# A change to a kernel

A Trainium2 kernel in raw Bass. Each change is traced through the code before it is run; then its result is given, and at the end why.

## The inputs

From the reference program:

~~~python
D_MODEL = 1024
BATCH = 1
SEQ = 128
DEPTH = 2
DEC_BATCH = 1
DEC_SEQ = 128
PAST_LEN = 128
GRID_W = 64
N_EVEN = (DEPTH + 1) // 2
N_ODD = DEPTH // 2
N_MOD = 6
EPS = 1e-6
H_A = 4
DH_A = 64
W_A = H_A * 2 * DH_A
Q_BLOCK = 128
ROPE_BASE = 10000.0
AXIS_FREQS = DH_A // 4
H_B = 4
DK_B = 128
DV_B = 128
W_B = H_B * DV_B
CONV_K = 5
DELTA_CHUNK = 64
IN_EVEN = 3 * W_A + 4 * W_B + 4 * H_B
W_C = D_MODEL
C_GROUPS = 4
C_CHUNK = 128
N_GROUPS = 4
E_PER_GROUP = 8
N_EXPERTS = N_GROUPS * E_PER_GROUP
TOP_K = 2
D_EXPERT = 256
kernel_name = "hybrid_diff_deltanet_gmlp_hmoe_prefix_step"
_drawn_inputs = setup_inputs
def setup_inputs(seed: int = 0) -> dict:
    key = jax.random.key(seed)
    ks = iter(jax.random.split(key, 40))
    nrm = lambda shape, s: jax.random.normal(next(ks), shape, jnp.float32) * s
    gain = lambda shape: 1.0 + nrm(shape, 0.1)
    d = D_MODEL
    return {
        "x_prompt": nrm((BATCH, SEQ, d), 1.0),
        "x_sample": nrm((DEC_BATCH, DEC_SEQ, d), 1.0),
        "cache_k": nrm((DEC_BATCH, N_EVEN, PAST_LEN, H_A, 2 * DH_A), 1.0),
        "cache_v": nrm((DEC_BATCH, N_EVEN, PAST_LEN, H_A, 2 * DH_A), 1.0),
        "state_fwd": nrm((DEC_BATCH, N_EVEN, H_B, DK_B, DV_B), 0.1),
        "state_bwd": nrm((DEC_BATCH, N_EVEN, H_B, DK_B, DV_B), 0.1),
        "c": nrm((DEC_BATCH, d), 1.0),
        "c_ctx": nrm((d,), 1.0),
        "norm_mix": gain((DEPTH, d)),
        "norm_ffn": gain((DEPTH, d)),
        "w_mod": nrm((DEPTH, d, N_MOD * d), d ** -0.5),
        "b_mod": nrm((DEPTH, N_MOD * d), 0.02),
        "w_in_even": nrm((N_EVEN, d, IN_EVEN), d ** -0.5),
        "conv_w": nrm((N_EVEN, CONV_K, 3 * W_B), CONV_K ** -0.5),
        "a_log": jnp.log(jax.random.uniform(next(ks), (N_EVEN, 2, H_B), jnp.float32, 1.0, 16.0)),
        "dt_bias": jnp.log(jnp.expm1(jax.random.uniform(next(ks), (N_EVEN, 2, H_B), jnp.float32, 0.001, 0.1))),
        "delta_norm": gain((N_EVEN, DV_B)),
        "lam_q": nrm((N_EVEN, 2, DH_A), 0.1),
        "lam_k": nrm((N_EVEN, 2, DH_A), 0.1),
        "subln": gain((N_EVEN, 2 * DH_A)),
        "w_out_even": nrm((N_EVEN, W_A + W_B, d), (W_A + W_B) ** -0.5),
        "w_in_odd": nrm((N_ODD, d, 2 * W_C), d ** -0.5),
        "sgu_ln_g": gain((N_ODD, W_C)),
        "sgu_ln_b": nrm((N_ODD, W_C), 0.02),
        "w_spatial": nrm((N_ODD, C_GROUPS, C_CHUNK, C_CHUNK), C_CHUNK ** -0.5),
        "b_spatial": 1.0 + nrm((N_ODD, C_GROUPS, C_CHUNK), 0.1),
        "w_out_odd": nrm((N_ODD, W_C, d), W_C ** -0.5),
        "w_router_group": nrm((DEPTH, d, N_GROUPS), d ** -0.5),
        "b_router_group": nrm((DEPTH, N_GROUPS), 0.01),
        "w_router_expert": nrm((DEPTH, d, N_EXPERTS), d ** -0.5),
        "b_router_expert": nrm((DEPTH, N_EXPERTS), 0.01),
        "w_exp_gate": nrm((DEPTH, N_EXPERTS, d, D_EXPERT), d ** -0.5),
        "w_exp_up": nrm((DEPTH, N_EXPERTS, d, D_EXPERT), d ** -0.5),
        "w_exp_down": nrm((DEPTH, N_EXPERTS, D_EXPERT, d), D_EXPERT ** -0.5),
        "final_norm": gain((d,)),
    }
def setup_inputs(seed=0):
    import zlib
    import numpy as np
    out = dict(_drawn_inputs(seed))
    spreads = {}
    factors = {'b_router_group': 4.215, 'sgu_ln_b': 2.808, 'b_router_expert': 2.669}
    for name, (base, spread) in spreads.items():
        noise = np.random.default_rng([zlib.crc32(name.encode()), seed]).standard_normal(out[name].shape)
        drawn = base * np.exp(spread * noise) if base else spread * noise
        out[name] = jnp.asarray(drawn.astype(out[name].dtype))
    for name, factor in factors.items():
        out[name] = (out[name] * factor).astype(out[name].dtype)
    return out
~~~

## The kernel

This version passes the check below. Parts that the changes do not touch are left out, as marked.

~~~python
import numpy as np
from contextlib import ExitStack
import concourse.bass as bass
from concourse import mybir
F32 = mybir.dt.float32
I32 = mybir.dt.int32
ALU = mybir.AluOpType
ACT = mybir.ActivationFunctionType
AX = mybir.AxisListType
P = 128
D = 1024
KT = D // P
NB = 2
T = NB * P
DEPTH = 2
N_MOD = 6
MT = N_MOD * KT
EPS = 1e-6
H = 4
DH = 64
WA = H * P
LAM_INIT = 0.8 - 0.6
CONV_K = 5
# ... lines 24 to 28 left out
PAIRS = NE // 2
LEVELS = 7
RING = 6
# ... lines 32 to 37 stand in the diff
C_SIN = C_COS + DH
# ... lines 39 to 43 left out
NC_COLS = C_LEV + 2 * LEVELS * P
# ... lines 45 to 49 left out
V_CONV = V_FIN + KT
V_DN = V_CONV + CONV_K * 3 * H
V_SUB = V_DN + 1
NV = V_SUB + 1
# ... lines 54 to 82 left out
class Semaphores:
    def __init__(self, sem):
# ... lines 85 to 93 left out
        self.a_fin = sem("a_fin")
        self.a_gelu = sem("a_gelu")
        self.a_gv = sem("a_gv")
        self.a_h = sem("a_h")
        self.a_hr = sem("a_hr")
        self.a_kd = sem("a_kd")
        self.a_l2 = sem("a_l2")
        self.a_lnr = sem("a_lnr")
        self.a_lx = sem("a_lx")
        self.a_mrow = sem("a_mrow")
        self.a_ors = sem("a_ors")
        self.a_osq = sem("a_osq")
# ... lines 106 to 109 left out
        self.a_rstd = sem("a_rstd")
        self.a_silu = sem("a_silu")
        self.a_silu_c = sem("a_silu_c")
        self.a_sq = sem("a_sq")
        self.a_sqc = sem("a_sqc")
        self.a_sqv = sem("a_sqv")
        self.a_st = sem("a_st")
        self.a_vn = sem("a_vn")
# ... lines 118 to 123 stand in the diff
        self.ld_levels = sem("ld_levels")
        self.ld_odd = sem("ld_odd")
        self.ld_router = sem("ld_router")
        self.ld_small = sem("ld_small")
        self.ld_state = sem("ld_state")
# ... lines 129 to 141 left out
        self.stored = sem("stored")
# ... lines 143 to 150 left out
        self.t_hr = sem("t_hr")
# ... lines 152 to 154 left out
        self.t_last = sem("t_last")
        self.t_ld = sem("t_ld")
        self.t_lg = sem("t_lg")
        self.t_lx = sem("t_lx")
        self.t_mod = sem("t_mod")
        self.t_ms = sem("t_ms")
        self.t_mx = sem("t_mx")
        self.t_o = sem("t_o")
# ... lines 163 to 169 left out
        self.t_u = sem("t_u")
        self.t_v = sem("t_v")
        self.t_vec = sem("t_vec")
        self.t_vn = sem("t_vn")
        self.t_wo = sem("t_wo")
        self.t_ws = sem("t_ws")
        self.t_x = sem("t_x")
        self.used = sem("used")
        self.v_a = sem("v_a")
# ... lines 179 to 181 left out
        self.v_cen = sem("v_cen")
        self.v_chain = sem("v_chain")
# ... lines 184 to 188 left out
        self.v_fin = sem("v_fin")
# ... lines 190 to 192 left out
        self.v_h = sem("v_h")
        self.v_hr = sem("v_hr")
        self.v_kd = sem("v_kd")
        self.v_l2 = sem("v_l2")
        self.v_last = sem("v_last")
# ... lines 198 to 200 left out
        self.v_mix = sem("v_mix")
        self.v_mixed = sem("v_mixed")
# ... lines 203 to 211 left out
        self.v_x = sem("v_x")
        self.v_xn = sem("v_xn")
        self.v_xt = sem("v_xt")
        self.v_y = sem("v_y")
# ... lines 216 to 223 left out
def build(nc, I, O):
    ctx = ExitStack()
    with ctx:
        def sem(name):
            return ctx.enter_context(nc.semaphore(name))
        S = Semaphores(sem)
# ... lines 230 to 234 left out
        xT = sb("xT", [P, KT, NB, P])
        hT = sb("hT", [P, KT, NB, P])
        const = sb("const", [P, NC_COLS])
        cols = sb("cols", [P, NV])
        condT = sb("condT", [P, NB, KT])
        modT = sb("modT", [P, DEPTH * MT, NB])
        mulA = sb("mulA", [P, 2 * DEPTH, KT, NB])
        rstd = sb("rstd", [P, T])
# ... lines 243 to 247 left out
        route_i = sb("route_i", [1, DEPTH, 16], I32)
# ... lines 249 to 254 stand in the diff
        epsc = const[:, C_EPS:C_EPS + 1]
        onec = const[:, C_EPS + 1:C_EPS + 2]
        def level(d, lev):
            o = C_LEV + (d * LEVELS + lev) * P
            return const[:, o:o + P]
        def part(at, shape):
            n = int(np.prod(shape))
            v = scratch[:, at:at + n]
            if len(shape) == 2:
                v = v.rearrange("p (a b) -> p a b", b=shape[1])
            elif len(shape) == 3:
                v = v.rearrange("p (a b c) -> p a b c", b=shape[1], c=shape[2])
            elif len(shape) == 4:
                v = v.rearrange("p (a b c d) -> p a b c d", b=shape[1], c=shape[2], d=shape[3])
            return v
        def bcast_mid(v, n):
            return v.unsqueeze(1).to_broadcast([P, n, v.shape[1]])
        def bcast_last(v, n):
            return v.unsqueeze(2).to_broadcast([P, v.shape[1], n])
        bank = [psum[:, b, :] for b in range(8)]
        def heads(v):
            return v.rearrange("p (h n) -> p h n", h=H)
# ... lines 277 to 292 left out
        sqx = part(E0 + 11872, (KT, T))
        osq = [part(E0 + 8288 + t * 2 * WA, (WA,)) for t in range(NB)]
        ors = [part(E0 + 8288 + t * 2 * WA + WA, (WA,)) for t in range(NB)]
        g_Lt = [part(E0 + g * 3072, (WA,)) for g in range(4)]
# ... lines 297 to 299 left out
        g_X = [part(E0 + g * 3072 + 2048, (WA,)) for g in range(4)]
        g_B = [part(E0 + g * 3072 + 2560, (WA,)) for g in range(4)]
        g_q = [None, None, part(E0 + 12288, (WA,)), part(E0 + 12800, (WA,))]
        S0 = hT[:, H:2 * H, :, :].rearrange("p h t n -> p (h t n)").rearrange("p (d x) -> p d x", d=2)
        uT = part(0, (KT, T))
        vtk = part(2048, (NB, D))
        sqo = part(4096, (KT, T))
        vsq = part(6144, (D,))
        lng = part(14200, (D,))
# ... lines 309 to 315 stand in the diff
        sg = part(3328, (FE,))
# ... lines 317 to 322 left out
        sqm = part(6400, (KT, T))
# ... lines 324 to 344 left out
        yrow = part(12000, (NB, D))
        sqf = part(14100, (KT, T))
# ... lines 347 to 365 left out
        lns = small[:, 466:468]
        lnr = small[:, 468:470]
# ... lines 368 to 379 left out
        for j in range(2):
# ... lines 381 to 387 stand in the diff
        moe_at.append(len(stream))
        stream += [("moe", 1)] * (3 * PAIRS)
        index = {s: n for n, s in enumerate(stream) if s[0] != "moe"}
# ... lines 391 to 396 left out
        def slot_kn(s):
            return ring[:, s, :].rearrange("p (k n) -> p k n", k=KT)
        def chunk_full(eng, name):
            c = index[name]
            eng.wait_ge(full[c % RING], 32 * (c // RING + 1))
            return c % RING
        block = ctx.enter_context(nc.Block())
        @block.sync
        def _(sp):
# ... lines 406 to 456 left out
            while c < len(stream):
# ... lines 458 to 470 left out
                dst = slot_kn(s)
# ... lines 472 to 482 stand in the diff
            def used(ins):
                ins.then_inc(S.used, 1)
# ... lines 485 to 489 left out
            for b in range(4):
                t, kh = b // 2, b % 2
# ... lines 492 to 513 left out
            pe.wait_ge(S.g_set, 1)
            mm(bank[7], zeros[:, 512:640], zeros[:, 0:512], start=True, stop=True)
            pe.wait_ge(S.a_silu_c, 1)
            for j in range(4):
# ... lines 518 to 535 stand in the diff
                used(last)
# ... lines 537 to 575 left out
            def scores(t):
                pe.wait_ge(S.a_at, 5)
                for hh in range(2 * H):
                    h, half = hh // 2, hh % 2
# ... lines 580 to 647 left out
            def kh(h, t):
                return convT[:, H + h, t, :]
# ... lines 650 to 684 left out
            for lev in range(1, LEVELS):
                for pair in range(2):
# ... lines 687 to 697 left out
                    for g in gs:
# ... lines 699 to 702 left out
                        for h in range(H):
                            q = slice(h * P, (h + 1) * P)
                            if lev < LEVELS - 1:
                                mm(bank[b + 1][:, q], g_DT[g][:, q], g_X[g][:, q], start=True, stop=True)
                            last = mm(bank[b + 2][:, q], g_X[g][:, q], g_DT[g][:, q], start=True, stop=True)
                        last.then_inc(S.t_ld, 1)
                if lev < 5:
# ... lines 710 to 721 stand in the diff
                pe.wait_ge(S.v_r, g + 1)
# ... lines 723 to 727 left out
            for t in range(NB):
                pe.wait_ge(S.a_vn, 2 * t + 2)
                for h in range(H):
                    q = slice(h * P, (h + 1) * P)
                    terms = []
                    for d in range(2):
# ... lines 734 to 740 stand in the diff
                if t == 0:
                    for g in range(2):
                        pe.wait_ge(S.v_kd, g + 1)
                        for h in range(H):
# ... lines 745 to 787 stand in the diff
                    if t == 1:
                        mm(bank[0][:, NE:2 * NE], ones, msk[:, 0, :], start=False, stop=True)
# ... lines 790 to 823 left out
            def moe_experts(l):
                n0 = l * PAIRS
# ... lines 826 to 831 stand in the diff
# ... lines 832 to 859 left out
            def moe_further(l):
# ... lines 861 to 885 left out
                mm(bank[0][:, 0:16], zeros[:, 512:640], zeros[:, 0:16], start=True, stop=True).then_inc(S.t_fin, 1)
            moe(0)
# ... lines 888 to 895 stand in the diff
                for m in range(4):
                    b = 2 * j + m // 2
                    for k in range(KT):
                        last = mm(bank[b][:, (m % 2) * T:(m % 2 + 1) * T], w[:, k, m * P:(m + 1) * P], hT[:, k, :, :],
                                  start=(k == 0), stop=(k == KT - 1))
# ... lines 901 to 943 stand in the diff
# ... lines 944 to 959 left out
            act.dma_start(brt[:, :, NG:], I["b_router_expert"].partition_broadcast(P)).then_inc(S.ld_router, 16)
            def inv_root(dst, src, scale, ev, n):
                A(dst, src, ACT.Ln, bias=epsc, scale=scale).then_inc(S.a_chain, 1)
                count[0] += 1
# ... lines 964 to 980 stand in the diff
                    act.wait_ge(S.t_mod, g)
                A(mrow, bank[7], ACT.Copy).then_inc(S.a_mrow, 1)
            act.wait_ge(S.v_cols, 1)
            A(condT[:, :, :].rearrange("p t k -> p (t k)"), cols[:, V_COND:V_COND + NB * KT], ACT.Silu).then_inc(S.a_silu_c, 1)
            for b in (2, 3):
                act.wait_ge(S.t_x, b + 1)
                A(xT[:, (b % 2) * 4:(b % 2) * 4 + 4, 1, :], heads(bank[1 + b]), ACT.Copy).then_inc(S.a_xt, 1)
# ... lines 988 to 994 stand in the diff
            act.wait_ge(S.g_set, 2)
            for u in (1, 3, 5):
                act.wait_ge(S.used, index[("in0", 3 + u // 2)] + 1)
# ... lines 998 to 1085 left out
            for g in range(2):
                act.wait_ge(S.t_st, g + 1)
                A(g_Lt[g], bank[3 if g == 0 else 1], ACT.Copy).then_inc(S.a_st, 1)
# ... lines 1089 to 1105 stand in the diff
                    act.wait_ge(S.t_hr, 4 * l + n + 1)
                    tokens_row(n, A).then_inc(S.a_hr, 1)
# ... lines 1108 to 1110 left out
                A(rs[:, 24:26], rs[:, 24:26], ACT.Exp).then_inc(S.a_rexp, 1)
# ... lines 1112 to 1118 stand in the diff
                A(yr[:, 0:4, :], bcast_mid(ones, 4), ACT.Copy, scale=0.0).then_inc(S.m_yr0, 1)
                act.wait_ge(S.m_gat, 2 * q0 + 2)
                A(xg[:, 4:8, :], heads(bank[0]), ACT.Copy).then_inc(S.m_xg1, 1)
# ... lines 1122 to 1133 left out
            def moe_further(l):
# ... lines 1135 to 1137 left out
                with act.If(n > 0):
                    with act.Fori(0, n) as i:
# ... lines 1140 to 1146 left out
                        A(yr[:, 0:4, :], heads(bank[1]), ACT.Copy).then_inc(f.f_act, 1)
                with act.Else():
                    act.nop()
# ... lines 1150 to 1163 stand in the diff
                    act.wait_ge(S.t_v, j + 1)
# ... lines 1165 to 1187 stand in the diff
            pool.memset(raw[:, :, :, 0:2].rearrange("p c t n -> p (c t) n"), 0.0)
            pool.memset(raw[:, :, :, P + 2:P + 4].rearrange("p c t n -> p (c t) n"), 0.0).then_inc(S.g_set, 1)
            pool.wait_ge(S.ld_levels, 16)
            for lev in range(1, LEVELS):
                for g in range(4):
                    if lev == 1:
                        pool.wait_ge(S.v_att, g + 1)
# ... lines 1195 to 1200 stand in the diff
            chain = [0]
            def link(ins):
                chain[0] += 1
                ins.then_inc(S.v_chain, 1)
                dve.wait_ge(S.v_chain, chain[0])
# ... lines 1206 to 1218 left out
            def gain(n, l, at, norm_col):
                V.scalar_tensor_tensor(mulA[:, n, :, :], modT[:, l * MT + at:l * MT + at + KT, :], 1.0,
                                       bcast_last(cols[:, norm_col:norm_col + KT], NB), ALU.add, ALU.mult).then_inc(S.v_a, 1)
# ... lines 1222 to 1237 stand in the diff
                V.tensor_copy(qkvt[:, 0, n * WA:(n + 1) * WA], bank[2 * n]).then_inc(S.v_qkv, 1)
            dve.wait_ge(S.g_set, 2)
# ... lines 1240 to 1257 left out
            for j in range(CONV_K):
                for ch in range(12):
# ... lines 1260 to 1263 left out
                    else:
                        dve.wait_ge(S.v_conv, 12 * (j - 1) + ch + 1)
                        ins = V.scalar_tensor_tensor(convT[:, ch, :, :], src, tap, convT[:, ch, :, :], ALU.mult, ALU.add)
# ... lines 1267 to 1365 left out
            for g in range(4):
# ... lines 1367 to 1369 left out
                else:
# ... lines 1371 to 1373 left out
                    V.tensor_tensor(heads(g_X[g]), heads(g_X[g]), bcast_last(beta[:, g * H:(g + 1) * H], P), ALU.mult).then_inc(S.v_r, 1)
            dve.wait_ge(S.a_kd, 1)
            for g in range(2):
                V.tensor_tensor(heads(g_D[g]), heads(ktok), bcast_last(ekd[:, g * H:(g + 1) * H], P), ALU.mult).then_inc(S.v_kd, 1)
            for t in range(NB):
# ... lines 1379 to 1392 stand in the diff
                        o = (m % 2) * T + t * P
# ... lines 1394 to 1403 stand in the diff
                gm, gcm, gs, pg = rs[:, 0:2], rs[:, 2:4], rs[:, 4:6], rs[:, 6:8]
# ... lines 1405 to 1432 left out
                for n in (1, 3):
# ... lines 1434 to 1440 stand in the diff
                dve.wait_ge(S.a_rexp, 2 * l + 2)
                w1, w2 = rs[:, 28:30], rs[:, 30:32]
                link(V.tensor_scalar(w1, rs[:, 24:26], 1.0, None, ALU.add))
# ... lines 1444 to 1470 left out
            def moe_experts(l):
                n0, q0 = l * PAIRS, l * (PAIRS + 1)
# ... lines 1473 to 1495 left out
            def moe_further(l):
# ... lines 1497 to 1499 left out
                with dve.If(n > 0):
# ... lines 1501 to 1529 left out
                    with dve.Fori(0, n) as i:
# ... lines 1531 to 1539 left out
                        V.tensor_copy(yr[:, 4:8, :], heads(bank[2])).then_inc(f.f_dve, 1)
                with dve.Else():
# ... lines 1542 to 1549 stand in the diff
            norm(3, 1, 0)
            for t in range(NB):
                dve.wait_ge(S.a_gv, 3 + t)
                link(V.tensor_reduce(lnm[:, t:t + 1], vtk[:, t, :], AX.X, ALU.add))
                link(V.tensor_scalar(lnm[:, t:t + 1], lnm[:, t:t + 1], 1.0 / D, None, ALU.mult))
                V.tensor_scalar(vtk[:, t, :], vtk[:, t, :], lnm[:, t:t + 1], None, ALU.subtract).then_inc(S.v_cen, 1)
            dve.wait_ge(S.a_lnr, 1)
            dve.wait_ge(S.ld_odd, 16 * 4)
# ... lines 1558 to 1580 stand in the diff
        "b_router_group", "w_router_expert", "b_router_expert", "w_exp_gate", "w_exp_up", "w_exp_down", "final_norm"]
_OUTS = {"y_prompt": (1, P, D), "y_sample": (1, P, D), "new_cache_k": (1, 1, P, H, P), "new_cache_v": (1, 1, P, H, P),
         "new_state_fwd": (1, 1, H, P, P), "new_state_bwd": (1, 1, H, P, P)}
def kernel(**inputs):
# ... lines 1585 to 1589 left out
    ins = {n[3:]: nc.dram_tensor(n, a.shape, mybir.dt.from_np(a.dtype), kind="ExternalInput").ap() for n, a in arrays.items()}
# ... lines 1591 to 1594 left out
~~~

## The check

Each version is built for the chip and then run in the instruction-level simulator with its race detector on. The run must end, and the outputs must be finite and agree with the reference within bounds. A version can fail by a data race, a semaphore race, a deadlock, NaN or inf, wrong values, a read of memory that it has not written, or a refusal by the build. The simulator fills memory that was never written with NaN and refuses most reads of bytes that still belong to an earlier tile.

## Change 1, to the kernel above

~~~diff
--- before.py
+++ after.py
@@ -32,6 +32,8 @@
 SLOT = 4096
 BIG = 1e30
 OVF = 8
+SQ0 = [None, 0, 1, 5, 9, 13]
+MS0 = [None, 0, 1, 3, 4, 6]
 C_ID, C_ONE, C_TRI = 0, P, 2 * P
 C_SLOT = C_TRI + 2 * P
 C_COS = C_SLOT + CAP
@@ -118,6 +120,7 @@
         self.a_ws = sem("a_ws")
         self.a_xt = sem("a_xt")
         self.g_bm = sem("g_bm")
+        self.g_s0 = sem("g_s0")
         self.g_set = sem("g_set")
         self.ld_attn = sem("ld_attn")
         self.ld_const = sem("ld_const")
@@ -249,6 +252,7 @@
         scratch = sb("scratch", [P, 19552])
         zeros = sb("zeros", [32, 640], mybir.dt.bfloat16)
         psum = ctx.enter_context(nc.psum_tensor("psum", [P, 8, 512], F32))
+        HR = [1, 4, 6, 7]
         ident = const[:, C_ID:C_ID + P]
         ones = const[:, C_ONE:C_ONE + P]
         tri = [const[:, C_TRI + d * P:C_TRI + d * P + P] for d in range(2)]
@@ -309,7 +313,7 @@
         lnb = part(15224, (D,))
         wsp = part(16248, (4, P))
         wsT = part(16760, (4, P))
-        bsp = scratch[0:1, 17272:17784]
+        bsp = part(17272, (4, P))
         hrow = part(0, (NB, KT, P))
         xg = part(2048, (KT, 2 * CAP))
         hid = part(3072, (FE,))
@@ -381,7 +385,7 @@
             put("out0", j)
         moe_at = [len(stream)]
         stream += [("moe", 0)] * (3 * PAIRS)
-        for j in range(4):
+        for j in (2, 3, 0, 1):
             put("in1", j)
         for j in range(2):
             put("out1", j)
@@ -472,11 +476,11 @@
                 load(c, s, [(dst[:, 0:4], src[:, 0:4]), (dst[:, 4:8], src[:, 4:8])])
                 c += 1
             y = [O["y_prompt"][0], O["y_sample"][0]]
-            for t in range(NB):
-                sp.wait_ge(S.v_fin, t + 1)
-                sp.wait_ge(S.a_fin, t + 1)
-                sp.dma_start(y[t], yrow[:, t, :]).then_inc(S.stored, 16)
-            sp.wait_ge(S.stored, 16 * 6)
+            for half in range(2):
+                for t in range(NB):
+                    sp.wait_ge([S.v_fin, S.a_fin][t], half + 1)
+                    sp.dma_start(y[t][:, half * 512:half * 512 + 512], yrow[:, t, half * 512:half * 512 + 512]).then_inc(S.stored, 16)
+            sp.wait_ge(S.stored, 16 * 8)
         @block.tensor
         def _(pe):
             mm = nc.tensor.matmul
@@ -518,18 +522,31 @@
                 mod_chunk(0, j)
             mod_turn(0)
             def mean_square(n, sq, b):
-                pe.wait_ge(S.a_sq, n)
                 for k in range(KT):
+                    if n == 1:
+                        if k == 0:
+                            pe.wait_ge(S.a_sq, 1)
+                    elif k % 2 == 0:
+                        pe.wait_ge(S.a_sq, SQ0[n] + k // 2 + 1)
                     last = mm(bank[b][:, 0:T], ones, sq[:, k, :], start=(k == 0), stop=(k == KT - 1))
                 last.then_inc(S.t_ms, 1)
+            def mean_square_of(n, sq, b, t):
+                for k in range(KT):
+                    if k % 4 == 0:
+                        pe.wait_ge(S.a_sq, SQ0[n] + 2 * t + k // 4 + 1)
+                    last = mm(bank[b][:, t * P:(t + 1) * P], ones, sq[:, k, t * P:(t + 1) * P], start=(k == 0), stop=(k == KT - 1))
+                last.then_inc(S.t_ms, 1)
+            def h_ready(n, i):
+                pe.wait_ge(S.v_h, 2 * (n - 1) + i + 1)
+                pe.wait_ge(S.a_h, 2 * (n - 1) + i + 1)
             mean_square(1, sqx, 5)
-            pe.wait_ge(S.v_h, 1)
-            pe.wait_ge(S.a_h, 1)
             for n in range(3):
                 s = chunk_full(pe, ("in0", n))
                 w = slot_kn(s)
                 for t in range(NB):
                     for k in range(KT):
+                        if n == 0 and t == 0 and k % 4 == 0:
+                            h_ready(1, k // 4)
                         last = mm(bank[2 * n + t], hT[:, k, t, :], w[:, k, :], start=(k == 0), stop=(k == KT - 1))
                     if t == 0:
                         last.then_inc(S.t_qkv, 1)
@@ -710,12 +727,12 @@
                     mod_chunk(1, 7 + lev)
                 elif lev == 5:
                     mod_turn(5)
-            pe.wait_ge(S.ld_state, 32)
+            pe.wait_ge(S.g_s0, 2)
             pe.wait_ge(S.v_lv, 24)
             for g in (2, 3):
                 for h in range(H):
                     q = slice(h * P, (h + 1) * P)
-                    last = mm(bank[3 * (g % 2)][:, q], kh(h, 1), S0[:, g % 2, q], start=True, stop=True)
+                    last = mm(bank[3 * (g % 2)][:, q], kh(h, 1), g_Lt[g][:, q], start=True, stop=True)
                 last.then_inc(S.t_ks, 1)
             VB = [1, 4, 2, 5]
             for g in range(4):
@@ -734,7 +751,7 @@
                         g = 2 * t + d
                         terms.append((g_B[g][:, q], g_att[g][:, q]))
                         if t == 1:
-                            terms.append((S0[:, d, q], g_q[g][:, q]))
+                            terms.append((g_Lt[g][:, q], g_q[g][:, q]))
                     for n, (a, b) in enumerate(terms):
                         last = mm(bank[6 if t == 0 else 0][:, q], a, b, start=(n == 0), stop=(n == len(terms) - 1))
                 last.then_inc(S.t_o, 1)
@@ -745,43 +762,42 @@
                             q = slice(h * P, (h + 1) * P)
                             last = mm(bank[3 if g == 0 else 1][:, q], g_D[g][:, q], g_B[g][:, q], start=True, stop=True)
                         last.then_inc(S.t_st, 1)
-            for t in range(NB):
                 pe.wait_ge(S.a_osq, NB + t + 1)
                 mm(bank[4 + t], ones, g_X[t], start=True, stop=True).then_inc(S.t_os, 1)
-            def project_out(name, ready, need):
-                pe.wait_ge(ready, need)
-                for m in range(KT):
-                    if m % 4 == 0:
-                        s = chunk_full(pe, (name, m // 4))
-                        w = slot_kn(s)
-                    for k in range(KT):
-                        last = mm(bank[m // 2][:, (m % 2) * T:(m % 2 + 1) * T], w[:, k, (m % 4) * P:(m % 4 + 1) * P],
-                                  hT[:, k, :, :], start=(k == 0), stop=(k == KT - 1))
-                    if m % 4 == 3:
-                        used(last)
-                    elif m % 2 == 1:
-                        last.then_inc(S.t_wo, 1)
-            project_out("out0", S.v_mixed, 4)
+            def project_out(l, name, ready, need):
+                w = [None, None]
+                for t in range(NB):
+                    pe.wait_ge(ready, need[t])
+                    for m in range(KT):
+                        if t == 0 and m % 4 == 0:
+                            w[m // 4] = slot_kn(chunk_full(pe, (name, m // 4)))
+                        for k in range(KT):
+                            last = mm(bank[2 * t + m // 4][:, (m % 4) * P:(m % 4 + 1) * P],
+                                      w[m // 4][:, k, (m % 4) * P:(m % 4 + 1) * P],
+                                      hT[:, k, t, :], start=(k == 0), stop=(k == KT - 1))
+                        if m % 4 == 3:
+                            if t == 1:
+                                used(last)
+                            else:
+                                last.then_inc(S.t_wo, 1)
+                        if t == 1 and m == 3:
+                            mean_square_of(2 * l + 2, sqm, 5, 0)
+            project_out(0, "out0", S.v_mixed, (3, 4))
             def moe(l):
-                mean_square(2 * l + 2, sqm, 5)
-                pe.wait_ge(S.v_h, 2 * l + 2)
-                pe.wait_ge(S.a_h, 2 * l + 2)
+                n = 2 * l + 2
                 pe.wait_ge(S.ld_router, 16 * 6)
                 for t in range(NB):
+                    if t == 1:
+                        mean_square_of(n, sqm, 5, 1)
+                    h_ready(n, t)
                     for k in range(KT):
                         last = mm(bank[0][:, t * 36:t * 36 + 36], hT[:, k, t, :], wrt[:, l, k, :],
                                   start=(k == 0), stop=(k == KT - 1))
-                last.then_inc(S.t_lg, 1)
-                for n in range(4):
-                    t, half = n // 2, n % 2
-                    if n == 3:
-                        pe.wait_ge(S.a_hr, 2 * l + 1)
-                    for k in range(4):
-                        last = nc.tensor.transpose(bank[1 + n % 3][:, k * P:(k + 1) * P], hT[:, half * 4 + k, t, :], ident)
-                    last.then_inc(S.t_hr, 1)
-                pe.wait_ge(S.g_set, 2)
-                for b in range(4):
-                    last = mm(bank[4 + b], zeros[:, 512:640], zeros[:, 0:512], start=True, stop=True, skip_group_check=True)
+                    last.then_inc(S.t_lg, 1)
+                    for half in range(2):
+                        for k in range(4):
+                            last = nc.tensor.transpose(bank[HR[2 * t + half]][:, k * P:(k + 1) * P], hT[:, half * 4 + k, t, :], ident)
+                        last.then_inc(S.t_hr, 1)
                 pe.wait_ge(S.v_mask, l + 1)
                 for t in range(NB):
                     mm(bank[0][:, t * NE:(t + 1) * NE], tri[0], msk[:, t, :], start=True, stop=(t == 0))
@@ -826,6 +842,8 @@
                 q0 = l * (PAIRS + 1)
                 pe.wait_ge(S.a_hr, 2 * l + 2)
                 pe.wait_ge(S.v_hr, 2 * l + 2)
+                for b in range(4):
+                    mm(bank[4 + b], zeros[:, 512:640], zeros[:, 0:512], start=True, stop=True, skip_group_check=True)
                 pe.wait_ge(S.v_pos, l + 1)
                 pe.wait_ge(S.m_p, 2 * q0 + 1)
                 gather(0, 3, S.m_gat)
@@ -888,8 +906,17 @@
             moe_experts(0)
             moe_further(0)
             mean_square(3, sqo, 1)
-            pe.wait_ge(S.v_h, 3)
-            pe.wait_ge(S.a_h, 3)
+            for j in range(2):
+                s = chunk_full(pe, ("in1", 2 + j))
+                w = slot_kn(s)
+                for t in range(NB):
+                    for k in range(KT):
+                        if j == 0 and t == 0 and k % 4 == 0:
+                            h_ready(3, k // 4)
+                        last = mm(bank[4 + 2 * j + t], hT[:, k, t, :], w[:, k, :], start=(k == 0), stop=(k == KT - 1))
+                    if t == 0:
+                        last.then_inc(S.t_v, 1)
+                used(last)
             for j in range(2):
                 s = chunk_full(pe, ("in1", j))
                 w = slot_kn(s)
@@ -901,43 +928,31 @@
                     if m == 1:
                         last.then_inc(S.t_u, 1)
                 used(last)
-            pe.wait_ge(S.v_y, 1)
-            for j in range(2):
-                s = chunk_full(pe, ("in1", 2 + j))
-                w = slot_kn(s)
-                for t in range(NB):
-                    for k in range(KT):
-                        last = mm(bank[4 + 2 * j + t], hT[:, k, t, :], w[:, k, :], start=(k == 0), stop=(k == KT - 1))
-                    if t == 0:
-                        last.then_inc(S.t_v, 1)
-                used(last)
             pe.wait_ge(S.ld_odd, 16 * 4)
-            pe.wait_ge(S.a_gelu, 1)
+            pe.wait_ge(S.a_gv, 4)
             for g in range(4):
-                last = nc.tensor.transpose(bank[0][:, g * P:(g + 1) * P], wsp[:, g, :], ident)
+                last = nc.tensor.transpose(bank[4][:, g * P:(g + 1) * P], wsp[:, g, :], ident)
             last.then_inc(S.t_ws, 1)
             pe.wait_ge(S.a_ws, 1)
-            pe.wait_ge(S.a_gelu, 4)
             for t in range(NB):
                 pe.wait_ge(S.v_ln, t + 1)
                 for m in range(KT):
-                    g = m // 2
-                    o = bank[2 * t + m // 4][:, (m % 4) * P:(m % 4 + 1) * P]
-                    mm(o, vtk[:, t, m * P:(m + 1) * P], wsT[:, g, :], start=True, stop=False)
-                    last = mm(o, const[0:1, C_ONE:C_ONE + P], bsp[:, g * P:(g + 1) * P], start=False, stop=True)
+                    last = mm(bank[4 + 2 * t + m // 4][:, (m % 4) * P:(m % 4 + 1) * P],
+                              vtk[:, t, m * P:(m + 1) * P], wsT[:, m // 2, :], start=True, stop=True)
                     if m % 4 == 3:
                         last.then_inc(S.t_mx, 1)
-            project_out("out1", S.v_mix, 4)
+            pe.wait_ge(S.a_gelu, 4)
+            project_out(1, "out1", S.v_mix, (2, 4))
             moe(1)
             moe_experts(1)
             moe_further(1)
             mean_square(5, sqf, 1)
-            pe.wait_ge(S.v_last, 1)
-            for n in range(4):
-                t, half = n // 2, n % 2
-                for k in range(4):
-                    last = nc.tensor.transpose(bank[2 + n][:, k * P:(k + 1) * P], hT[:, half * 4 + k, t, :], ident)
-                last.then_inc(S.t_last, 1)
+            for half in range(2):
+                pe.wait_ge(S.v_last, half + 1)
+                for t in range(NB):
+                    for k in range(4):
+                        last = nc.tensor.transpose(bank[2 + 2 * t + half][:, k * P:(k + 1) * P], hT[:, half * 4 + k, t, :], ident)
+                    last.then_inc(S.t_last, 1)
         @block.scalar
         def _(act):
             A = nc.scalar.activation
@@ -964,17 +979,21 @@
                 act.wait_ge(S.a_chain, count[0])
                 A(dst, dst, ACT.Exp, scale=-0.5).then_inc(ev, 1)
             count = [0]
-            def norm(n, sq, b, l, shift):
-                A(sq.rearrange("p k n -> p (k n)"), xT[:, :, :, :].rearrange("p k t n -> p (k t n)"), ACT.Square).then_inc(S.a_sq, 1)
-                act.wait_ge(S.t_ms, n)
-                inv_root(rstd[:, :], bank[b][:, 0:T], 1.0 / D, S.a_rstd, n)
-                if l is None:
-                    return
-                act.wait_ge(S.v_xn, n)
-                for k in range(KT):
-                    last = A(hT[:, k, 1, :], hT[:, k, 1, :], ACT.Identity, scale=mulA[:, n - 1, k, 1:2],
-                             bias=modT[:, l * MT + shift + k, 1:2])
+            def squares(n, sq, k0, k1, t0, t1):
+                A(sq[:, k0:k1, t0 * P:t1 * P], xT[:, k0:k1, t0:t1, :].rearrange("p k t n -> p k (t n)"), ACT.Square).then_inc(S.a_sq, 1)
+            def modulate(n, l, shift, k0, k1, t):
+                for k in range(k0, k1):
+                    last = A(hT[:, k, t, :], hT[:, k, t, :], ACT.Identity, scale=mulA[:, n - 1, k, t:t + 1],
+                             bias=modT[:, l * MT + shift + k, t:t + 1])
                 last.then_inc(S.a_h, 1)
+            def root_mean(n, b, t0, t1):
+                act.wait_ge(S.t_ms, MS0[n] + (t0 if n in (2, 4) else 0) + 1)
+                inv_root(rstd[:, t0 * P:t1 * P], bank[b][:, t0 * P:t1 * P], 1.0 / D, S.a_rstd, 0)
+            def norm(n, b, l, shift):
+                root_mean(n, b, 0, NB)
+                for half in range(2):
+                    act.wait_ge(S.v_xn, 2 * (n - 1) + half + 1)
+                    modulate(n, l, shift, 4 * half, 4 * half + 4, 1)
             def mod_row(g):
                 act.wait_ge(S.used, index[("mod", g // 3, 4 * (g % 3) + 3)] + 1)
                 if g > 0:
@@ -988,7 +1007,8 @@
             mod_row(0)
             act.wait_ge(S.a_xt, 2)
             act.wait_ge(S.v_xt, 2)
-            norm(1, sqx, 5, 0, 0)
+            squares(1, sqx, 0, KT, 0, NB)
+            norm(1, 5, 0, 0)
             for n in range(3):
                 act.wait_ge(S.used, index[("in0", n)] + 1)
                 A(qkvt[:, 1, n * WA:(n + 1) * WA], bank[2 * n + 1], ACT.Copy).then_inc(S.a_qkv, 1)
@@ -1089,17 +1109,24 @@
                 act.wait_ge(S.a_st, g + 1)
                 out = [O["new_state_fwd"], O["new_state_bwd"]][g]
                 act.dma_start(out[0, 0].rearrange("h k v -> k h v"), heads(g_Lt[g])).then_inc(S.stored, 16)
-            act.wait_ge(S.t_o, 4)
-            A(g_X[1], bank[0], ACT.Square).then_inc(S.a_osq, 1)
             for t in range(NB):
+                if t == 1:
+                    act.wait_ge(S.t_o, 4)
+                    A(g_X[1], bank[0], ACT.Square).then_inc(S.a_osq, 1)
                 act.wait_ge(S.t_os, NB + t + 1)
                 inv_root(g_X[2 + t], bank[4 + t], 1.0 / P, S.a_ors, NB + t + 1)
             def moe(l):
-                act.wait_ge(S.v_x, l + 1)
-                norm(2 * l + 2, sqm, 5, l, 3 * KT)
+                n = 2 * l + 2
+                for t in range(NB):
+                    for half in range(2):
+                        act.wait_ge(S.v_x, 4 * l + 2 * t + half + 1)
+                        squares(n, sqm, 4 * half, 4 * half + 4, t, t + 1)
+                    root_mean(n, 5, t, t + 1)
+                    act.wait_ge(S.v_xn, 2 * (n - 1) + t + 1)
+                    modulate(n, l, 3 * KT, 4, KT, t)
                 if l == 0:
                     act.dma_start(wsp[:, :, :], I["w_spatial"][0].rearrange("g p q -> p g q")).then_inc(S.ld_odd, 16)
-                    act.dma_start(bsp, I["b_spatial"].rearrange("a g p -> a (g p)")).then_inc(S.ld_odd, 16)
+                    act.dma_start(bsp, I["b_spatial"][0].partition_broadcast(P)).then_inc(S.ld_odd, 16)
                     act.dma_start(lng, I["sgu_ln_g"][0].partition_broadcast(P)).then_inc(S.ld_odd, 16)
                     act.dma_start(lnb, I["sgu_ln_b"][0].partition_broadcast(P)).then_inc(S.ld_odd, 16)
                 for n in (0, 2):
@@ -1112,7 +1139,7 @@
             def tokens_row(n, op):
                 t, half = n // 2, n % 2
                 return op(hrow[:, t, :, half * 64:half * 64 + 64],
-                          bank[1 + n % 3].rearrange("p (a k) -> p k a", k=KT), ACT.Copy)
+                          bank[HR[n]].rearrange("p (a k) -> p k a", k=KT), ACT.Copy)
             def moe_experts(l):
                 n0, q0 = l * PAIRS, l * (PAIRS + 1)
                 act.wait_ge(S.g_set, 2)
@@ -1150,14 +1177,21 @@
             moe(0)
             moe_experts(0)
             moe_further(0)
-            act.wait_ge(S.v_y, 1)
-            norm(3, sqo, 1, 1, 0)
-            for b in range(4):
-                if b % 2 == 0:
-                    act.wait_ge(S.t_u, b // 2 + 1)
-                else:
-                    act.wait_ge(S.used, index[("in1", b // 2)] + 1)
-                A(uT[:, 2 * b:2 * b + 2, :].rearrange("p k n -> p (k n)"), bank[b], ACT.Gelu_apprx_tanh).then_inc(S.a_gelu, 1)
+            def stream_squares(n, sq):
+                for b in range(4):
+                    act.wait_ge(S.v_y, SQ_Y[n] + b + 1)
+                    squares(n, sq, 2 * b, 2 * b + 2, 0, NB)
+            SQ_Y = {3: 0, 5: 4}
+            def layer_norm_scale():
+                for t in range(NB):
+                    act.wait_ge(S.v_cen, t + 1)
+                    if t == 1:
+                        act.wait_ge(S.a_sqv, 1)
+                    A(vsq, vtk[:, t, :], ACT.Square, accum_out=lns[:, t:t + 1]).then_inc(S.a_sqv, 1)
+                act.wait_ge(S.a_sqv, 2)
+                inv_root(lnr, lns, 1.0 / D, S.a_lnr, 1)
+            stream_squares(3, sqo)
+            norm(3, 1, 1, 0)
             for n in range(4):
                 j, t = n // 2, n % 2
                 if t == 0:
@@ -1165,23 +1199,24 @@
                 else:
                     act.wait_ge(S.used, index[("in1", 2 + j)] + 1)
                 A(vtk[:, t, j * 512:(j + 1) * 512], bank[4 + n], ACT.Gelu_apprx_tanh).then_inc(S.a_gv, 1)
+            for b in range(4):
+                if b % 2 == 0:
+                    act.wait_ge(S.t_u, b // 2 + 1)
+                else:
+                    act.wait_ge(S.used, index[("in1", b // 2)] + 1)
+                A(uT[:, 2 * b:2 * b + 2, :].rearrange("p k n -> p (k n)"), bank[b], ACT.Gelu_apprx_tanh).then_inc(S.a_gelu, 1)
+                if b == 1:
+                    layer_norm_scale()
             act.wait_ge(S.t_ws, 1)
-            A(wsT[:, :, :].rearrange("p g n -> p (g n)"), bank[0], ACT.Copy).then_inc(S.a_ws, 1)
-            for t in range(NB):
-                act.wait_ge(S.v_cen, t + 1)
-                if t == 1:
-                    act.wait_ge(S.a_sqv, 1)
-                A(vsq, vtk[:, t, :], ACT.Square, accum_out=lns[:, t:t + 1]).then_inc(S.a_sqv, 1)
-            act.wait_ge(S.a_sqv, 2)
-            inv_root(lnr, lns, 1.0 / D, S.a_lnr, 1)
+            A(wsT[:, :, :].rearrange("p g n -> p (g n)"), bank[4], ACT.Copy).then_inc(S.a_ws, 1)
             moe(1)
             moe_experts(1)
             moe_further(1)
-            act.wait_ge(S.v_y, 2)
-            norm(5, sqf, 1, None, 0)
-            for n in (1, 3):
-                act.wait_ge(S.t_last, n + 1)
-                A(yrow[:, n // 2, 512:1024], bank[2 + n], ACT.Copy).then_inc(S.a_fin, 1)
+            stream_squares(5, sqf)
+            root_mean(5, 1, 0, NB)
+            for half in range(2):
+                act.wait_ge(S.t_last, 2 * half + 2)
+                A(yrow[:, 1, 512 * half:512 * half + 512], bank[4 + half], ACT.Copy).then_inc(S.a_fin, 1)
         @block.gpsimd
         def _(pool):
             pool.memset(zeros[:, :], 0.0).then_inc(S.g_set, 1)
@@ -1195,6 +1230,10 @@
                     else:
                         pool.wait_ge(S.t_lx, (lev - 2) * 4 + g + 1)
                     nc.gpsimd.tensor_tensor(heads(g_B[g]), heads(g_Lt[g]), bcast_mid(level(g % 2, lev), H), ALU.mult).then_inc(S.g_bm, 1)
+            pool.wait_ge(S.ld_state, 32)
+            pool.wait_ge(S.g_bm, 4 * (LEVELS - 1))
+            for d in range(2):
+                pool.tensor_copy(g_Lt[2 + d], S0[:, d, :]).then_inc(S.g_s0, 1)
         @block.vector
         def _(dve):
             V = nc.vector
@@ -1222,16 +1261,21 @@
             modulation(0)
             dve.wait_ge(S.v_mod, 1)
             gain(0, 0, KT, V_NMIX)
+            def modulate(n, l, shift, k0, k1, t):
+                for k in range(k0, k1):
+                    last = V.tensor_scalar(hT[:, k, t, :], hT[:, k, t, :], mulA[:, n - 1, k, t:t + 1],
+                                           modT[:, l * MT + shift + k, t:t + 1], ALU.mult, ALU.add)
+                last.then_inc(S.v_h, 1)
             def norm(n, l, shift):
-                dve.wait_ge(S.a_rstd, n)
-                V.tensor_tensor(hT[:, :, :, :].rearrange("p k t n -> p k (t n)"), xT[:, :, :, :].rearrange("p k t n -> p k (t n)"),
-                                bcast_mid(rstd[:, :], KT), ALU.mult).then_inc(S.v_xn, 1)
-                dve.wait_ge(S.v_xn, n)
+                dve.wait_ge(S.a_rstd, MS0[n] + 1)
                 dve.wait_ge(S.v_a, 1 if n == 1 else 4)
-                for k in range(KT):
-                    last = V.tensor_scalar(hT[:, k, 0, :], hT[:, k, 0, :], mulA[:, n - 1, k, 0:1],
-                                           modT[:, l * MT + shift + k, 0:1], ALU.mult, ALU.add)
-                last.then_inc(S.v_h, 1)
+                for half in range(2):
+                    k = 4 * half
+                    V.tensor_tensor(hT[:, k:k + 4, :, :].rearrange("p k t n -> p k (t n)"),
+                                    xT[:, k:k + 4, :, :].rearrange("p k t n -> p k (t n)"),
+                                    bcast_mid(rstd[:, :], 4), ALU.mult).then_inc(S.v_xn, 1)
+                    dve.wait_ge(S.v_xn, 2 * (n - 1) + half + 1)
+                    modulate(n, l, shift, k, k + 4, 0)
             norm(1, 0, 0)
             for n in range(3):
                 dve.wait_ge(S.t_qkv, n + 1)
@@ -1379,14 +1423,16 @@
                 dve.wait_ge(S.a_ors, NB + t + 1)
                 link(V.scalar_tensor_tensor(g_X[t], bank[6 if t == 0 else 0], cols[:, V_DN:V_DN + 1], g_X[2 + t], ALU.mult, ALU.mult))
                 V.tensor_tensor(hT[:, H:2 * H, t, :], heads(g_X[t]), gateT[:, :, t, :], ALU.mult).then_inc(S.v_mixed, 1)
-            def residual(name, l, n0):
-                for b in range(4):
-                    if b % 2 == 0:
-                        dve.wait_ge(S.t_wo, n0 + b // 2 + 1)
+            def residual(name, l, t):
+                for half in range(2):
+                    if t == 0:
+                        dve.wait_ge(S.t_wo, 2 * l + half + 1)
                     else:
-                        dve.wait_ge(S.used, index[(name, b // 2)] + 1)
-                    last = add_scaled(bank[b], b, l * MT + 2 * KT)
-                last.then_inc(S.v_x, 1)
+                        dve.wait_ge(S.used, index[(name, half)] + 1)
+                    for m in range(4 * half, 4 * half + 4):
+                        last = V.scalar_tensor_tensor(xT[:, m, t, :], bank[2 * t + half][:, (m % 4) * P:(m % 4 + 1) * P],
+                                                      modT[:, l * MT + 2 * KT + m, t:t + 1], xT[:, m, t, :], ALU.mult, ALU.add)
+                    last.then_inc(S.v_x, 1)
             def add_scaled(src, b, at):
                 for m in (2 * b, 2 * b + 1):
                     for t in range(NB):
@@ -1394,10 +1440,16 @@
                         ins = V.scalar_tensor_tensor(xT[:, m, t, :], src[:, o:o + P], modT[:, at + m, t:t + 1],
                                                      xT[:, m, t, :], ALU.mult, ALU.add)
                 return ins
-            residual("out0", 0, 0)
             def moe(l):
-                norm(2 * l + 2, l, 3 * KT)
-                dve.wait_ge(S.t_lg, l + 1)
+                n = 2 * l + 2
+                for t in range(NB):
+                    residual(["out0", "out1"][l], l, t)
+                    dve.wait_ge(S.a_rstd, MS0[n] + t + 1)
+                    dve.wait_ge(S.v_a, 4)
+                    V.tensor_tensor(hT[:, :, t, :], xT[:, :, t, :], bcast_mid(rstd[:, t * P:(t + 1) * P], KT), ALU.mult).then_inc(S.v_xn, 1)
+                    dve.wait_ge(S.v_xn, 2 * (n - 1) + t + 1)
+                    modulate(n, l, 3 * KT, 0, 4, t)
+                dve.wait_ge(S.t_lg, 2 * l + 2)
                 dve.wait_ge(S.stored, 16 * 4)
                 link(V.tensor_tensor(lg, bank[0][:, 0:72].rearrange("p (t n) -> p t n", t=2),
                                      brt[:, l, :].unsqueeze(1).to_broadcast([P, 2, 36]), ALU.add))
@@ -1434,7 +1486,7 @@
                     dve.wait_ge(S.t_hr, 4 * l + n + 1)
                     t, half = n // 2, n % 2
                     V.tensor_copy(hrow[:, t, :, half * 64:half * 64 + 64],
-                                  bank[1 + n % 3].rearrange("p (a k) -> p k a", k=KT)).then_inc(S.v_hr, 1)
+                                  bank[HR[n]].rearrange("p (a k) -> p k a", k=KT)).then_inc(S.v_hr, 1)
                 dve.wait_ge(S.a_rexp, 2 * l + 1)
                 link(V.tensor_reduce(gs, ge, AX.X, ALU.add))
                 link(V.reciprocal(pg, gs))
@@ -1542,8 +1594,7 @@
                     dve.nop()
                 dve.wait_ge(S.t_fin, l + 1)
                 for b in range(4):
-                    last = add_scaled(bank[4 + b], b, l * MT + 5 * KT)
-                last.then_inc(S.v_y, 1)
+                    add_scaled(bank[4 + b], b, l * MT + 5 * KT).then_inc(S.v_y, 1)
             moe(0)
             moe_experts(0)
             moe_further(0)
@@ -1558,23 +1609,26 @@
             for t in range(NB):
                 link(V.scalar_tensor_tensor(vtk[:, t, :], vtk[:, t, :], lnr[:, t:t + 1], lng, ALU.mult, ALU.mult))
                 V.tensor_tensor(vtk[:, t, :], vtk[:, t, :], lnb, ALU.add).then_inc(S.v_ln, 1)
+            dve.wait_ge(S.a_gelu, 4)
             for n in range(4):
                 t, half = n // 2, n % 2
                 dve.wait_ge(S.t_mx, n + 1)
-                V.tensor_tensor(hT[:, 4 * half:4 * half + 4, t, :], heads(bank[n]),
-                                uT[:, 4 * half:4 * half + 4, t * P:(t + 1) * P], ALU.mult).then_inc(S.v_mix, 1)
-            residual("out1", 1, 2)
+                out = hT[:, 4 * half:4 * half + 4, t, :]
+                link(V.tensor_tensor(out.rearrange("p (g c) n -> p g c n", c=2), bank[4 + n].rearrange("p (g c n) -> p g c n", g=2, c=2),
+                                     bsp[:, 2 * half:2 * half + 2, :].unsqueeze(2).to_broadcast([P, 2, 2, P]), ALU.add))
+                V.tensor_tensor(out, out, uT[:, 4 * half:4 * half + 4, t * P:(t + 1) * P], ALU.mult).then_inc(S.v_mix, 1)
             moe(1)
             moe_experts(1)
             moe_further(1)
-            dve.wait_ge(S.a_rstd, 5)
+            dve.wait_ge(S.a_rstd, MS0[5] + 1)
             for k in range(KT):
                 last = V.scalar_tensor_tensor(hT[:, k, :, :].rearrange("p t n -> p (t n)"), xT[:, k, :, :].rearrange("p t n -> p (t n)"),
                                               cols[:, V_FIN + k:V_FIN + k + 1], rstd[:, :], ALU.mult, ALU.mult)
-            last.then_inc(S.v_last, 1)
-            for t in range(NB):
-                dve.wait_ge(S.t_last, 2 * t + 1)
-                V.tensor_copy(yrow[:, t, 0:512], bank[2 + 2 * t]).then_inc(S.v_fin, 1)
+                if k % 4 == 3:
+                    last.then_inc(S.v_last, 1)
+            for half in range(2):
+                dve.wait_ge(S.t_last, 2 * half + 1)
+                V.tensor_copy(yrow[:, 0, 512 * half:512 * half + 512], bank[2 + half]).then_inc(S.v_fin, 1)
 _INS = ["x_prompt", "x_sample", "cache_k", "cache_v", "state_fwd", "state_bwd", "c", "c_ctx", "norm_mix", "norm_ffn",
         "w_mod", "b_mod", "w_in_even", "conv_w", "a_log", "dt_bias", "delta_norm", "lam_q", "lam_k", "subln",
         "w_out_even", "w_in_odd", "sgu_ln_g", "sgu_ln_b", "w_spatial", "b_spatial", "w_out_odd", "w_router_group",
~~~

### Trace

1. Hunks in order.
- SQ0 and MS0 offset tables are added, plus semaphore `g_s0` and `HR = [1, 4, 6, 7]` for transpose banks.
- `bsp` grows from one partition to `part(17272, (4, P))`.
- The stream loads in1 as 2, 3, 0, 1.
- Stores become four halves; the final `stored` wait is 16*8.
- `mean_square` waits per slice; `mean_square_of` and `h_ready` are new.
- PE reads S0 through `g_Lt[2]` and `g_Lt[3]`, copied by the Pool engine.
- The `t_os` matmul moves inside the per-t output loop.
- `project_out` goes token tile by token tile: t=0 to banks 0 and 1, t=1 to banks 2 and 3, with needs (3, 4) and (2, 4).
- `moe` works per t; the zeroing of banks 4 to 7 moves into `moe_experts`.
- Odd layer: v chunks come before u, the mix goes to banks 4 to 7, and the bias is added on VectorE.
- ACT and DVE are rearranged to match; the tail is split in halves.

2. Do the tables agree with the increments? `a_sq`: n=1 gives 1, n=2 gives 2 tiles × 2 halves = 4 (total 5), n=3 gives 4 (9), n=4 gives 4 (13). SQ0 is 0, 1, 5, 9, 13. `t_ms` and `a_rstd`: 1, 2, 1, 2, 1, so the bases are 0, 1, 3, 4, 6. `v_xn`, `v_h` and `a_h` rise by two per n for n=1 to 4, and the waits use 2*(n-1)+i+1. All agree.

3. Stores: `stored` had 6 in total with two y stores, so four came earlier. Now 4+4 = 8. `v_fin` and `a_fin` each rise once per half, and `[S.v_fin, S.a_fin][t]` waits half+1. DVE waits `t_last` 1 and 3, ACT 2 and 4. PE order (half 0: t 0, 1; half 1: t 0, 1) gives those counts for banks 2, 4, 3, 5, which match `bank[2 + half]` and `bank[4 + half]`.

4. `g_Lt[2 + d]`: the copy follows `pool.wait_ge(S.g_bm, 4 * (LEVELS - 1))`, so the engine's own 24 products, which read g_Lt, have finished. The Trainium skill's GPSIMD page warns only of a Pool instruction that reads partitions a different core wrote in the preceding one; here the copy overwrites what the products read, and this wait orders that pair. PE waits `g_s0` 2 before reading. VectorE's writes to g_Lt before the levels are in lines left out, but the products read them. Both operands are SBUF, which is legal for that engine.

5. Output of the delta part, layer 0. PE prints `mm(bank[6 if t == 0 else 0][:, q], a, b, ...)`: tile 0's result sits in bank 6, tile 1's in bank 0. Who reads bank 0? ACT with `A(g_X[1], bank[0], ACT.Square)`, and DVE with `link(V.scalar_tensor_tensor(g_X[t], bank[6 if t == 0 else 0], ...))` at t=1.

6. When may `project_out(0, ...)` overwrite bank 0? Run it by hand. t=0: `pe.wait_ge(ready, need[0])` is `v_mixed >= 3`. Then m=0 takes chunk out0/0 and writes `bank[2 * 0 + 0 // 4]` = bank 0, columns 0:128, with start at k=0. m=1 to 3 fill the rest of bank 0, m=4 to 7 fill bank 1.

7. Which increment is the third? DVE's closing loop adds one `v_mixed` per t, and the former requirement was 4 in all, so two come from elsewhere, in lines left out; no printed DVE line after the loop raises `v_mixed`. With the other two in before the loop, 3 means DVE finished t=0: bank 6 read, `hT[:, H:2 * H, 0, :]` written. The t=1 pass, whose link reads bank 0, comes after that increment in DVE's program.

8. Does another wait hold PE until the DVE read of bank 0? PE's last ones are `a_osq >= NB + 2`, then the matmul into bank 5 with `t_os`. `a_osq` of t=1 closes only ACT's Square of bank 0. DVE's t=1 read waits `a_ors >= NB + 2`, which ACT raises only after `t_os` NB+2, that is, after the PE matmul just before `project_out`. ACT still runs a Ln and an Exp over 512 columns before DVE may start. Meanwhile PE needs only `v_mixed` 3 and `chunk_full` for out0, a DMA load. Nothing in either wait depends on DVE's t=1 read.

9. So a PE write to bank 0 and the DVE read of bank 0 are unordered, in the same quadrants. The PSUM page says any two engines on one bank × quadrant need a semaphore between them, whatever the address. Here even the addresses coincide: the first matmul group clears and overwrites the columns DVE still needs. The former code waited for 4 and so had this read behind it. If PE comes first, tile 1's delta output is also lost.

10. Could the count rescue it? Only if 3 required both delta increments, meaning one other increment arrived after the loop; no printed line does that, and the residual calls now sit in `moe`. Increments of another engine, if unordered with DVE's, would leave 3 ambiguous rather than ordered.

11. Remaining places. Layer 1: `project_out` t=0 with `v_mix` 2 writes banks 0 and 1, last read by the Gelu on ACT; `pe.wait_ge(S.a_gelu, 4)` closes it, and the mix results are in banks 4 to 7. `mean_square_of` into bank 5 comes after need 4. In layer 0, bank 5 was read by ACT for `a_ors`, behind `v_mixed` 4.

12. `moe` banks: router bank 0 and transposes into 1, 4, 6, 7 follow `h_ready` and the `a_sq` waits, behind residual's reads of banks 0 and 1. The zero matmuls follow `a_hr` and `v_hr` 2l+2, so banks 4, 6 and 7 are emptied.

13. Odd layer: v into banks 4 to 7 after `h_ready(3, ...)`; `wsT` transposes into bank 4 after `a_gv` 4; mixes after `a_ws`. ACT's `layer_norm_scale` at b=1 waits `v_cen`, which DVE gives after `a_gv` 3+t, so no cycle appears. The four-dimensional `bsp` add has one PSUM input and one SBUF input.

14. Weighing: the tables, stores, copies and the odd layer hold. The early start of out0's tile 0 is the fault: bank 0 is written by TensorE while VectorE's read of tile 1's delta output is unordered. Wrong values would follow from the same overlap, but the race detector should meet the pair first. The forecast is a data race on PSUM bank 0.

Verdict before the run: it fails with a data race (chance of passing: 5 in 100).

### Result

The version failed with a data race.

~~~text
PsumBankConflict: PSUM bank conflict (core 0): DVE READ(psum) and the earlier PE WRITE(psum) both use PSUM bank 0, partitions 0-31, and nothing orders them: the earlier instruction is PE instruction #1529 and engine DVE is only synchronized with PE instructions through #1515.
Prior Instruction I-2182 :  PE Matmult out=[dt.float32@psum_set+128:[[4096, 128], [1, 128]]] in=[dt.float32@hT_set+1280:[[2048, 128], [1, 128]], dt.float32@ring_set+6784:[[24576, 128], [1, 128]]] start_tensor_calc=False stop_tensor_calc=False tile_size=(128, 128) tile_position=(0, 0) 
Current Instruction I-4345 : DVE TensorScalarPtr wait:S[a_ors]>=4 out=[dt.float32@scratch_set+10752:[[19552, 128], [1, 512]]] in=[dt.float32@psum_set:[[4096, 128], [1, 512]], dt.float32@cols_set+212:[[214, 128], [1, 1]], dt.float32@scratch_set+16896:[[19552, 128], [1, 512]]] op0=AluOpType.mult reverse0=False op1=AluOpType.mult reverse1=False apply_transpose=False is_tensor_scalar_addr=False is_scalar_tensor_tensor=True is_tensor_tensor_scan=False negate_second_output=False  update:S[v_chain]++1
~~~

## Trying a fix

Steps 6 to 9 found it: I-2182, PE #1529, writes bank 0 at offset 128 after `v_mixed` 3, while I-4345, DVE's tile-1 read waiting `a_ors` 4, is ordered only through #1515. Tile 1's delta output needs a bank outside 0 and 1; bank 2 is refilled only after `v_mixed` 4.

~~~diff
--- before.py
+++ after.py
@@ -754,5 +754,5 @@
                             terms.append((g_Lt[g][:, q], g_q[g][:, q]))
                     for n, (a, b) in enumerate(terms):
-                        last = mm(bank[6 if t == 0 else 0][:, q], a, b, start=(n == 0), stop=(n == len(terms) - 1))
+                        last = mm(bank[6 if t == 0 else 2][:, q], a, b, start=(n == 0), stop=(n == len(terms) - 1))
                 last.then_inc(S.t_o, 1)
                 if t == 0:
@@ -1113,5 +1113,5 @@
                 if t == 1:
                     act.wait_ge(S.t_o, 4)
-                    A(g_X[1], bank[0], ACT.Square).then_inc(S.a_osq, 1)
+                    A(g_X[1], bank[2], ACT.Square).then_inc(S.a_osq, 1)
                 act.wait_ge(S.t_os, NB + t + 1)
                 inv_root(g_X[2 + t], bank[4 + t], 1.0 / P, S.a_ors, NB + t + 1)
@@ -1422,5 +1422,5 @@
             for t in range(NB):
                 dve.wait_ge(S.a_ors, NB + t + 1)
-                link(V.scalar_tensor_tensor(g_X[t], bank[6 if t == 0 else 0], cols[:, V_DN:V_DN + 1], g_X[2 + t], ALU.mult, ALU.mult))
+                link(V.scalar_tensor_tensor(g_X[t], bank[6 if t == 0 else 2], cols[:, V_DN:V_DN + 1], g_X[2 + t], ALU.mult, ALU.mult))
                 V.tensor_tensor(hT[:, H:2 * H, t, :], heads(g_X[t]), gateT[:, :, t, :], ALU.mult).then_inc(S.v_mixed, 1)
             def residual(name, l, t):
~~~

Tile 0's projection then fills banks 0 and 1 while VectorE reads bank 2; tile 1's projection reaches bank 2 after `v_mixed` 4, behind that read. No count changes. `VB` puts a value in bank 2 first; its readout is likely behind `a_vn` 4, which PE awaits before tile 1. Left-out users of bank 2, or a later fault in the large odd-layer and tail rearrangement that this stop hid, are the remaining risk. Chance of passing: 77 in 100.

The patched version passed the check.

The run confirms that tile 1's delta output can sit in bank 2 on PE, ACT and DVE, with the `(3, 4)` counts kept; the patched version was not run on a chip. The patch cures the fault and gives up neither overlap nor part of the change. That `VB`'s value in bank 2 is read out behind `a_vn` 4 was a guess at left-out lines, which the pass fits. The printed lines show no second place to mend.

## Why change 1 failed

The rule is that of the PSUM page: two engines on one bank and quadrant need a semaphore between them. Before the change, `project_out("out0", S.v_mixed, 4)` supplied it, since PE waited for both tiles before the projection wrote any bank.

A chip would be harmed if the two overlapped: the same page says that TensorE and VectorE on one bank and quadrant raise `PSUM_COLLISION` and that colliding reads return wrong data (not run).

The trace in hindsight. Steps 6 to 9 decided the case, and they hold.

Step 7 rested on left-out lines for the two other `v_mixed` increments, and took them to come before the loop. The conflict fits that reading but does not print those lines.

Steps 2 to 4 and 11 to 13 closed doubts that the failing run did not settle in full. The patched version keeps the lines they judge and passes, which supports them in the simulator without testing each alone. No second fault showed.

To carry over. When a wait is lowered from the full count so that matmuls start on one tile early, list the PSUM banks those matmuls overwrite and check that every access to them by another engine that the full count had covered is still ordered before those matmuls, by the lowered count or by another wait, since two engines must be ordered by bank and quadrant.
